# A change to a kernel

A Trainium2 kernel in Tile. Each change is traced through the code before it is run; then its result is given, and at the end why.

## The inputs

From the reference program:

~~~python
D_MODEL = 1024
BATCH = 1
SEQ = 512
DEPTH = 1
GRID_W = 64
CTX_LEN = 256
N_Q_HEADS = 8
N_KV_HEADS = 2
HEAD_DIM = 64
GROUP = N_Q_HEADS // N_KV_HEADS
ATTN_DIM = N_Q_HEADS * HEAD_DIM
KV_DIM = N_KV_HEADS * HEAD_DIM
CONV_DIM = D_MODEL - ATTN_DIM
MIX_DIM = ATTN_DIM + CONV_DIM
CONV_K = 3
OFF_K = ATTN_DIM
OFF_V = OFF_K + KV_DIM
OFF_B = OFF_V + KV_DIM
OFF_C = OFF_B + CONV_DIM
OFF_U = OFF_C + CONV_DIM
MIX_IN_DIM = OFF_U + CONV_DIM
D_FF = 2816
N_MOD = 9
ROPE_THETA = 10000.0
Q_BLOCK = 128
ATTN_SCALE = HEAD_DIM ** -0.5
EPS = 1e-6
CHUNK = 64
N_META = 16
DN_HEADS = 8
DN_DK = 128
DN_DV = 256
DN_CONV = 4
DN_QK = DN_HEADS * DN_DK
DN_V = DN_HEADS * DN_DV
SB_HEADS = 8
SB_DH = 128
SB_W = SB_HEADS * SB_DH
SB_BLOCK = 128
D_FF_2 = -(-8 * D_MODEL // (3 * 256)) * 256
PROJ_WIDTH = 2 * DN_QK + 2 * DN_V + 2 * DN_HEADS + 3 * SB_W + 2 * D_MODEL
RMS_EPS = 1e-6
L2_EPS = 1e-6
_drawn_inputs = setup_inputs
def setup_inputs(seed=0):
    out = dict(first_inputs(seed))
    for name, value in second_inputs(seed + 1).items():
        if name != "x":
            out[name + "_2"] = value
    return out
def setup_inputs(seed=0):
    import zlib
    import numpy as np
    out = dict(_drawn_inputs(seed))
    spreads = {}
    factors = {'norm_ffn1': 5.793,
     'q_norm': 8.0,
     'k_norm': 8.0,
     'attn_out_norm': 4.316,
     'conv_out_norm': 4.358,
     'norm_ffn2': 6.478,
     'norm_mix_gain_2': 4.062,
     'dn_out_norm_gain_2': 8.0,
     'sb_q_norm_gain_2': 27.492,
     'sb_k_norm_gain_2': 26.957,
     'norm_ffn_gain_2': 12.953}
    for name, (base, spread) in spreads.items():
        noise = np.random.default_rng([zlib.crc32(name.encode()), seed]).standard_normal(out[name].shape)
        drawn = base * np.exp(spread * noise) if base else spread * noise
        out[name] = __import__('jax').numpy.asarray(drawn.astype(out[name].dtype))
    for name, factor in factors.items():
        out[name] = (out[name] * factor).astype(out[name].dtype)
    return out
~~~

## The kernel

This version passes the check below. Parts that the changes do not touch are left out, as marked.

~~~python
import heapq
import itertools
from contextlib import ExitStack
import numpy as np
import concourse.bass as bass
import concourse.tile as tile
from concourse import mybir
F32 = mybir.dt.float32
F32R = mybir.dt.float32r
I32 = mybir.dt.int32
AF = mybir.ActivationFunctionType
ALU = mybir.AluOpType
AX = mybir.AxisListType
PSUM = bass.MemoryType.PSUM
P = 128
D = 1024
KD = 8
S = 512
C = 256
NM = 16
T = S + NM
NF = 22
# ... lines 23 to 103 left out
INS = ["xt", "ctxt", "metat", "vec", "cst", "rope", "eye", "wada", "w1i", "w1o", "wmi", "wmo", "w2i", "w2o",
       "win", "wab", "wbd", "wbs", "wo", "w3i", "w3o"]
class K:
# ... lines 107 to 112 left out
        self.V, self.A, self.T = tc.nc.vector, tc.nc.scalar, tc.nc.tensor
# ... lines 114 to 125 left out
    def tt(self, out, a, b, op):
        return self.V.tensor_tensor(out=out, in0=a, in1=b, op=op)
    def stt(self, out, a, s, b, op0, op1):
        return self.V.scalar_tensor_tensor(out=out, in0=a, scalar=s, in1=b, op0=op0, op1=op1)
# ... lines 130 to 133 left out
    def act(self, out, a, func, bias=0.0, scale=1.0, **kw):
        return self.A.activation(out=out, in_=a, func=func, bias=bias, scale=scale, **kw)
    def split(self, h, l, src):
        self.act(h, src, AF.Copy)
        self.tt(l, src, h.bitcast(F32), ALU.subtract)
    def wload(self, ap, n, pre=None):
        raw = self.perm.tile([P, 1024], F32, name="raw", tag="raw", bufs=3)
        if pre is not None:
            pre(raw)
        else:
            dst = raw[:, :n]
            if len(ap.shape) == 3 and ap.shape[1] * ap.shape[2] == n:
                dst = dst.rearrange("p (a b) -> p a b", b=ap.shape[2])
            self.nc.sync.dma_start(dst, ap)
        wh = self.perm.tile([P, 1024], F32R, name="wh", tag="wh", bufs=self.NW)
        wl = self.perm.tile([P, 1024], F32R, name="wl", tag="wl", bufs=self.NW)
        self.split(wh[:, :n], wl[:, :n], raw[:, :n])
        return wh, wl
    def run(self, jobs, bg=None, ahead=1, hold=()):
        loaded = {}
        def load(i):
            if i < len(jobs) and i not in loaded:
                with ExitStack() as es:
                    if i in hold:
                        for ins in self.last_r:
                            es.enter_context(self.tc.issue_after(ins.ins))
                    loaded[i] = [self.wload(*l) for l in jobs[i][0]]
        for i in range(len(jobs)):
            for j in range(i, i + ahead + 1):
                load(j)
            jobs[i][1](loaded.pop(i))
            if bg:
                bg(i)
    def mm3(self, out, w, y, start, stop):
        outs = out if isinstance(out, list) else [out]
        ys = y if isinstance(y, list) else [y]
        for i, (a, b) in enumerate(((0, 0), (0, 1), (1, 0))):
            for o, yy in zip(outs, ys):
                last = self.T.matmul(o, lhsT=w[a], rhs=yy[b], start=start and i == 0, stop=stop and i == 2)
        return last
    def later(self, steps, fn):
        heapq.heappush(self.events, (self.step + steps, next(self.order), fn))
    def tick(self, last):
        with self.tc.issue_after(last.ins):
# ... lines 178 to 182 left out
    def gemm(self, outs, ws, nk, ys, k0=0, start=True, stop=True):
        for k in range(nk):
            wh, wl = ws[k // 8]
            c = (k % 8) * P
            m = self.mm3(outs, (wh[:, c:c + P], wl[:, c:c + P]), ys(k0 + k), start and k == 0, stop and k == nk - 1)
# ... lines 188 to 190 left out
    def open_mm(self, bufs=2):
        self.es_mm.close()
        self.mmb = bufs
        self.pmm = self.es_mm.enter_context(self.tc.tile_pool(name="pmm", bufs=1, space=PSUM))
    def mmtile(self):
        return self.pmm.tile([P, 1024], F32, name="mm", tag="mm", bufs=self.mmb)
    def rsqrt(self, out, v, a):
        self.act(a, v, AF.Ln)
        self.act(out, a, AF.Exp, scale=-0.5)
        square = self.act(a, out, AF.Square)
        self.stt(v, v, -0.5, a, ALU.mult, ALU.mult)
        return square, self.stt(out, v, 1.5, out, ALU.add, ALU.mult)
    def rsqrt_small(self, out, v, a, b):
        self.ts(a.bitcast(I32), v.bitcast(I32), 1, ALU.logical_shift_right)
        self.ts(out.bitcast(I32), a.bitcast(I32), -1.0, ALU.mult, float(0x5F3759DF), ALU.add)
        for _ in range(3):
            self.tt(a, out, out, ALU.mult)
            self.stt(b, v, -0.5, a, ALU.mult, ALU.mult)
            self.stt(out, b, 1.5, out, ALU.add, ALU.mult)
    def pin(self, after):
        with self.tc.issue_after(after.ins):
            return self.A.preload_act_table_set(NEXP)
    def sq_add(self, f, src, lo, hi, pool, scale=1.0):
        if f == 0:
            self.act(self.acc[:, lo:hi], src, AF.Square, scale=scale)
        else:
            q = pool.tile([P, hi - lo], F32, name="sq", tag=f"sq{hi - lo}", bufs=2)
            self.act(q, src, AF.Square, scale=scale)
            self.tt(self.acc[:, lo:hi], self.acc[:, lo:hi], q, ALU.add)
    def r_from_acc(self, r, spans, pool, bank, n=D):
        v = pool.tile([P, 770], F32, name="rv", tag="tg", bufs=1 if pool.name == "m1" else 2)
        a = pool.tile([P, 770], F32, name="ra", tag="tu", bufs=2)
        for i, (ca, cr, k) in enumerate(spans):
            ps = bank()
            self.T.matmul(ps[:, :k], lhsT=self.cs("ones"), rhs=self.acc[:, ca:ca + k], start=True, stop=True)
            self.ts(v[:, cr:cr + k], ps[:, :k], 1.0 / n, ALU.mult, EPS, ALU.add)
            o = slice(cr, cr + k)
            self.last_r = self.rsqrt(r[:, o], v[:, o], a[:, o])
    def make_y(self, k, src, gain, dh, dl):
        self.act(dh, src, AF.Copy, scale=gain)
        self.stt(dl, src, gain, dh.bitcast(F32), ALU.mult, ALU.subtract)
    def ffn(self, kind, w_in, w_out, groups, pool, fin, bg=None, early=None, remade=None):
# ... lines 233 to 237 left out
        def ys(k):
            y, z = self.yh[k], self.yl[k]
            if kind == "A":
                return [(y[:, :512], z[:, :512]), (self.ych[k], self.ycl[k])]
            if kind == "B":
                return [(y[:, :256], z[:, :256]), (y[:, 256:514], z[:, 256:514])]
            return [(y[:, :512], z[:, :512])]
        def outs(ps):
            return {"A": [ps[:, :512], ps[:, 512:770]], "B": [ps[:, :256], ps[:, 512:770]], "C": [ps[:, :512]]}[kind]
        def scaled(ps, nm, more=False):
# ... lines 248 to 264 left out
        def gate2(f):
            def go(ws):
                ps = self.mmtile()
# ... lines 268 to 272 left out
        def up2(f, slot):
            def go(ws):
                ps = self.mmtile()
                self.gemm([ps[:, :512]], ws, KD, remade[1])
                t = pool.tile([P, wide], F32, name="tu", tag="tu", bufs=2)[:, :512]
                hh = pool.tile([P, n], F32R, name="hh", tag=f"hh{slot}")
                hl = pool.tile([P, n], F32R, name="hl", tag=f"hl{slot}")
                self.tt(t, ps[:, :512], gu.pop(f)[:, :512], ALU.mult)
                self.split(hh, hl, t)
                hid[f] = (hh, hl)
            return go
        def gate(f):
            def go(ws, ps=None):
                if ps is None:
                    ps = self.mmtile()
                    self.gemm(outs(ps), ws, KD, ys)
# ... lines 289 to 293 left out
        def up(f, slot):
            def go(ws, ps=None):
                if ps is None:
                    ps = self.mmtile()
                    self.gemm(outs(ps), ws, KD, ys)
                t = scaled(ps, "tu", ws is None)
                g = gu.pop(f)
                hh = pool.tile([P, n], F32R, name="hh", tag=f"hh{slot}")
                hl = pool.tile([P, n], F32R, name="hl", tag=f"hl{slot}")
                for c, o, w, b in parts:
                    if kind == "C":
                        self.tt(t[:, c:c + w], t[:, c:c + w], g[:, c:c + w], ALU.mult)
                    else:
                        self.stt(t[:, c:c + w], t[:, c:c + w], t[:, b:b + 1], g[:, c:c + w], ALU.add, ALU.mult)
                    self.split(hh[:, o:o + w], hl[:, o:o + w], t[:, c:c + w])
                hid[f] = (hh, hl)
            return go
        def out(grp, f, last):
            def go(ws):
                ps = self.mmtile()
                pieces = lambda k: [(hid[grp[k]][0][:, o:o + w], hid[grp[k]][1][:, o:o + w]) for o, _, w in halves]
                self.gemm([ps[:, c:c + w] for _, c, w in halves], ws, len(grp), pieces)
                fin(f, ps, last)
            return go
        jobs = []
        for gi, grp in enumerate(groups):
            for i, f in enumerate(grp):
                new = remade and len(jobs) >= remade[0]
                jobs.append(([(w_in[f], 1024)], (gate2 if new else gate)(f)))
                jobs.append(([(w_in[NF + f], 1024)], (up2 if new else up)(f, i)))
# ... lines 324 to 331 stand in the diff
        lo = [pool.tile([P, S], F32R, name=f"zl{k}", tag=f"zl{k}") for k in range(KD)]
        def one(k):
            t = pool.tile([P, S], F32, name="zt", tag="zt", bufs=2)
            self.tt(t, self.x[k], self.r[:, :S], ALU.mult)
            if shift is None:
                self.make_y(k, t, gain(k), hi[k], lo[k])
            else:
                self.ts(t, t, gain(k), ALU.mult, shift(k), ALU.add)
                self.split(hi[k], lo[k], t)
        def step(i):
            if 0 < i <= KD // 2:
                for k in (2 * i - 2, 2 * i - 1):
                    self.later(4 * (k % 2) + 1, lambda k=k: one(k))
        return step, lambda k: [(hi[k], lo[k])]
    def ada_dma(self, raw, m, k):
        return self.nc.sync.dma_start(raw, self.d["wada"][k * P:(k + 1) * P, m * D:(m + 1) * D])
    def ada_out(self, m, dst, src):
# ... lines 349 to 367 stand in the diff
                self.split(wh, wl, raws[h])
                for i, w in enumerate((wh, wl)):
                    self.T.matmul(ps[h][:4], lhsT=self.csr4[:, k, :], rhs=w, start=k == 0 and i == 0, stop=k == KD - 1 and i == 1)
            yield
# ... lines 372 to 378 stand in the diff
        for i, dst in enumerate((self.mx, self.mc)):
            self.ada_out(m, dst[:, m, :], t[:, :, i])
            self.tt(dst[:, m, :], dst[:, m, :], t[:, :, 2 + i], ALU.add)
    def ada_dve(self, m, pool, psum):
        n = 2 if m < 5 else 1
        acc = [pool.tile([P, 1024], F32, name="aacc", tag=f"aacc{i}", bufs=1) for i in range(n)]
        for k in range(KD):
            raw = pool.tile([P, 1024], F32, name="araw", tag="araw", bufs=2)
            self.ada_dma(raw, m, k)
            for i in range(n):
                c = self.csil[:, k, i:i + 1]
                if k == 0:
                    self.ts(acc[i], raw, c, ALU.mult)
                else:
                    self.stt(acc[i], raw, c, acc[i], ALU.mult, ALU.add)
            yield
        for i in range(n):
            dst = (self.mx, self.mc)[i]
            t = pool.tile([P, 1024], F32, name="atr", tag="araw", bufs=2)
# ... lines 398 to 404 stand in the diff
                self.tt(dst[sl, m, :], ps[sl, :32].rearrange("p (t q) -> p t q", q=4)[:, :, q],
                        self.vec("b_ada", m * 8, 8)[sl], ALU.add)
            yield
    def ffn1(self):
        tc, nc = self.tc, self.nc
        with ExitStack() as es:
            pool = es.enter_context(tc.tile_pool(name="f1", bufs=1, side="left", reuse_waits="tile"))
            psum = es.enter_context(tc.tile_pool(name="pf1", bufs=1, space=PSUM))
            self.ctx = [pool.tile([P, C], F32, name="ctx", tag=f"ctx{k}") for k in range(KD)]
            cs = pool.tile([P, 16], F32, name="cs")
            nc.sync.dma_start(self.vect, self.d["vec"])
            nc.sync.dma_start(self.cst[:, :P], self.d["cst"][:, :P])
            self.csil = pool.tile([P, 8, 2], F32, name="csil")
            cc = self.vec("c", 0, 16)
            self.pin(self.act(cs, cc, AF.Silu))
            self.V.tensor_copy(self.csil, cs.rearrange("p (c k) -> p k c", c=2))
            self.csr4 = pool.tile([P, 8, 4], F32R, name="csr4")
            self.split(self.csr4[:, :, :2], self.csr4[:, :, 2:], self.csil)
            def slots(k):
                wh = self.perm.tile([P, 1024], F32R, name="wh", tag="wh", bufs=self.NW)
                wl = self.perm.tile([P, 1024], F32R, name="wl", tag="wl", bufs=self.NW)
                return [(wh[:, h * 512:(h + 1) * 512], wl[:, h * 512:(h + 1) * 512]) for h in range(2)]
# ... lines 427 to 484 stand in the diff
                        for o, a, b, start, stop in pair if k == 0 else pair[::-1]:
                            self.T.matmul(o, lhsT=a, rhs=b, start=start, stop=stop)
                    post(None, p)
                for k in range(KD):
                    self.act(self.ych[k][:, :2], sh[:, k, 0].bitcast(F32), AF.Copy)
                    self.V.tensor_copy(self.ycl[k][:, :2], sh[:, k, 1].bitcast(F32))
                self.act(self.cstr[:, 0:P], self.cs("sl"), AF.Copy)
                self.act(self.cstr[:, P:2 * P], self.cs("ti"), AF.Copy)
                self.sel = pool.tile([P, P], F32, name="sel")
                nc.sync.dma_start(self.sel, self.d["cst"][:, NPERM + P:])
            g2 = pool.tile([P, 2, 8], F32, name="g2")
            g4 = pool.tile([P, 2, 8], F32, name="g4")
            def rest():
                for m in range(2, 9):
                    yield from self.ada_dve(m, pool, psum)
                    if m == 2:
                        self.ts(g2[:, 0], self.mx[:, 2, :], 0.5, ALU.mult)
                        self.ts(g2[:, 1], self.mc[:, 2, :], 0.5, ALU.mult)
                    if m == 4:
                        for i, mm in enumerate((self.mx, self.mc)):
                            self.stt(g4[:, i], mm[:, 4, :], 1.0, self.vec("norm_mix", 0, 8), ALU.add, ALU.mult)
            gen = rest()
            def bg(i):
                if i > 2:
                    next(gen, None)
            def fin(f, ps, last):
                self.stt(self.x[f], ps[:, 128:640], g2[:, 0, f:f + 1], self.x[f], ALU.mult, ALU.add)
                self.stt(self.ctx[f], ps[:, 640:896], g2[:, 1, f:f + 1], self.ctx[f], ALU.mult, ALU.add)
                if last:
                    self.dump("x1", f, self.x[f])
                    self.dump("c1", f, self.ctx[f])
                    self.make_y(f, self.x[f], g4[:, 0, f:f + 1], self.yh[f][:, :512], self.yl[f][:, :512])
                    self.make_y(f, self.ctx[f], g4[:, 1, f:f + 1], self.ych[f][:, 2:], self.ycl[f][:, 2:])
                    for i, m in ((0, self.mx), (1, self.mc)):
                        self.split(self.ych[f][:, i:i + 1], self.ycl[f][:, i:i + 1], m[:, 3, f:f + 1])
                        self.V.tensor_copy(self.yh[f][:, 512:514], self.ych[f][:, 0:2].bitcast(F32))
                        self.V.tensor_copy(self.yl[f][:, 512:514], self.ycl[f][:, 0:2].bitcast(F32))
                    self.sq_add(f, self.x[f], 0, 512, pool)
                    self.sq_add(f, self.ctx[f], 512, 768, pool)
            self.ffn("A", self.d["w1i"], self.d["w1o"], [list(range(0, 8)), list(range(8, 15)), list(range(15, 22))],
# ... lines 525 to 530 stand in the diff
        W = self.d["wmi"]
        with ExitStack() as es:
            pool = es.enter_context(tc.tile_pool(name="m1", bufs=1, side="left", reuse_waits="tile"))
            es_p = es.enter_context(ExitStack())
            psum = es_p.enter_context(tc.tile_pool(name="pm1", bufs=1, space=PSUM))
            tg = "s"
            rope = pool.tile([P, 2 * S], F32, name="rope")
            nc.sync.dma_start(rope, self.d["rope"])
            cos, sin = rope[:, :S], rope[:, S:]
            blk = pool.tile([P, P], F32, name="blk")
            nc.sync.dma_start(blk, self.d["cst"][:, NPERM:NPERM + P])
            bank = lambda: psum.tile([P, 512], F32, name=tg, tag=tg, bufs=2)
            self.r_from_acc(r, [(0, 0, 512), (512, 514, 256)], pool, bank)
# ... lines 544 to 552 left out
            def ysA(k):
                return [(self.yh[k][:, :512], self.yl[k][:, :512]), (self.ych[k], self.ycl[k])]
            def ysB(k):
                y, z = self.yh[k], self.yl[k]
                return [(y[:, :256], z[:, :256]), (y[:, 256:514], z[:, 256:514])]
            def kv_in(ws):
                ps = self.mmtile()
# ... lines 560 to 566 left out
            def x_in(ws, out):
                ps = self.mmtile()
# ... lines 569 to 573 left out
            def head_norm(o, n, gain):
# ... lines 575 to 577 left out
                for c in range(0, n, 512):
                    w = min(512, n - c)
                    ps = bank()
# ... lines 581 to 584 left out
                self.stt(o, o, gain, q[:, :n], ALU.mult, ALU.mult)
# ... lines 586 to 591 left out
            def job_k(ws):
# ... lines 593 to 595 left out
                for g in range(2):
                    a, b = slice(64 * g, 64 * g + 64), slice(64 - 64 * g, 128 - 64 * g)
                    for dst in (a, b):
                        self.act(ksh[g][dst], o[a], AF.Copy)
                    for dst in (a, b):
                        self.tt(ksl[g][dst], o[a], ksh[g][a].bitcast(F32), ALU.subtract)
            def job_v(ws):
                o = kv_in(ws)
                for c0, n in ((0, 4), (4, 2)):
                    ps = psum.tile([P, 512], F32, name="pt", tag="t", bufs=2)
                    for c in range(n):
                        self.T.transpose(ps[:, c * P:(c + 1) * P], o[:, (c0 + c) * P:(c0 + c + 1) * P], self.cs("ident"))
                    src = ps[:, :n * P].rearrange("p (c g d) -> p c g d", c=n, g=2)
                    for g in range(2):
                        self.split(vs[:, c0:c0 + n, g, 0:64], vs[:, c0:c0 + n, g, 64:128], src[:, :, g, :])
            def job_q(j):
                def go(ws):
# ... lines 613 to 616 left out
                    for e in range(2):
                        a, b = slice(64 * e, 64 * e + 64), slice(64 - 64 * e, 128 - 64 * e)
                        t = qs[2 * j + e]
                        self.act(t[a], o[a], AF.Copy)
                        self.tt(t[b], o[a], t[a].bitcast(F32), ALU.subtract)
                return go
            jobs = [([(W[4], 1024)], job_k), ([(W[5], 1024)], job_v)]
            jobs += [([(W[j], 1024)], job_q(j)) for j in range(4)]
            self.run(jobs)
            yc.close()
            es_p.close()
            self.open_mm()
            psum = es_p.enter_context(tc.tile_pool(name="pm2", bufs=1, space=PSUM))
            tg, ns2 = "t", 1
            p2 = es.enter_context(tc.tile_pool(name="m2", bufs=1, side="right", reuse_waits="tile"))
            def unit(h, half):
                g, e, j = h // 4, h % 2, h // 2
                pr = []
                for qt in range(2):
                    q0 = (half * 2 + qt) * P
                    lq = qs[h][:, q0:q0 + P]
                    sx = psum.tile([P, 1024], F32, name="sx", tag="s2", bufs=ns2)
                    for i, kk in enumerate((ksh[g], ksl[g])):
# ... lines 640 to 645 left out
                    self.act(pt, sx[:, :768], AF.Exp, bias=st[:, 2:3], scale=0.125, accum_out=st[:, 3:4])
                    self.V.reciprocal(st[:, 6:7], st[:, 3:4])
                    self.act(pt, pt, AF.Copy, scale=st[:, 6:7])
                    pr.append(pt)
                    yield
                pp = []
                for c in range(3):
                    ps = psum.tile([P, 512], F32, name="pt", tag="t", bufs=2)
# ... lines 654 to 660 left out
                    pp.append((h_, l_))
                yield
                ps = psum.tile([P, 512], F32, name="pt", tag="t", bufs=2)
# ... lines 664 to 668 left out
                self.act(tmp[:64], ps[64:, :256], AF.Copy)
                self.tt(at[j][64 * e:64 * e + 64, half * 256:half * 256 + 256], ps[:64, :256], tmp[:64], ALU.add)
                if e == 1 and half == 1:
                    self.dump("a", j, at[j])
                    self.make_y(j, at[j], self.vec("attn_out_norm", j), qs[2 * j], qs[2 * j + 1])
                    self.sq_add(j, at[j], 512, 1024, p2)
                yield
            def attention():
                act = []
                todo = [(h, half) for h in range(8) for half in range(2)]
                while todo or act:
                    if todo and len(act) < 3:
                        act.append(unit(*todo.pop(0)))
                    for u in list(act):
                        if next(u, "end") == "end":
                            act.remove(u)
                        yield
            gen = attention()
            def bg(i):
                for _ in range(5):
                    next(gen, None)
            hold = {}
            def job_in(nm, j):
                def go(ws):
                    t = p2.tile([P, 514], F32, name=nm, tag=nm, bufs=1) if nm != "cc" else pool.tile([P, 768], F32, name=nm, tag="to", bufs=2)
                    if nm == "cu":
# ... lines 695 to 702 left out
                        self.stt(sct[j], t[:, 1:513], w(1), sct[j], ALU.mult, ALU.add)
                        self.stt(sct[j], t[:, 2:514], w(2), sct[j], ALU.mult, ALU.add)
# ... lines 705 to 713 left out
            jobs = []
            for j in range(4):
                jobs += [([(W[10 + j], 1024)], job_in("cc", j)), ([(W[14 + j], 1024)], job_in("cu", j)),
                         ([(W[6 + j], 1024)], job_in("cb", j))]
            self.run(jobs, bg)
            g7 = pool.tile([P, 8], F32, name="g7")
            self.stt(g7, self.mx[:, 7, :], 1.0, self.vec("norm_ffn2", 0, 8), ALU.add, ALU.mult)
            def job_out(ops, f, last):
                def go(ws):
                    ps = self.mmtile()
                    self.gemm([ps[:, :512]], ws, 4, lambda k: [ops[k]])
                    t = pool.tile([P, 770], F32, name="tu", tag="tu", bufs=2)[:, :512]
                    self.tt(t, ps[:, :512], (ra if last else rc)[:, :512], ALU.mult)
                    self.stt(self.x[f], t, self.mx[:, 5, f:f + 1], self.x[f], ALU.mult, ALU.add)
                    if last:
                        self.dump("x2", f, self.x[f])
                        self.make_y(f, self.x[f], g7[:, f:f + 1], self.yh[f][:, :512], self.yl[f][:, :512])
                        for i in range(2):
                            self.split(self.yh[f][:, 512 + i:513 + i], self.yl[f][:, 512 + i:513 + i], self.mx[:, 6, f:f + 1])
# ... lines 733 to 735 left out
            co = [(self.yh[j][:, :512], self.yl[j][:, :512]) for j in range(4)]
            for j in range(4):
                self.make_y(j, sct[j], self.vec("conv_out_norm", j), *co[j])
            rc = pool.tile([P, 770], F32, name="to", tag="to", bufs=2)
            self.r_from_acc(rc, [(0, 0, 256), (256, 256, 256)], pool, bank, n=512)
            ao = [(qs[2 * j], qs[2 * j + 1]) for j in range(4)]
            ra = pool.tile([P, 770], F32, name="to", tag="to", bufs=2)
            def finish(ws):
                for _ in gen:
                    pass
                self.r_from_acc(ra, [(512, 0, 512)], pool, bank, n=512)
            jobs = [([(wo[f, :, 4:8, :], 512)], job_out(co, f, False)) for f in range(KD)]
            jobs.insert(7, ([], finish))
            jobs += [([(wo[f, :, 0:4, :], 512)], job_out(ao, f, True)) for f in range(KD)]
            self.run(jobs, bg)
            self.r_from_acc(self.r, [(0, 0, 256), (256, 256, 256)], pool, bank)
    def ffn2(self):
        tc, nc = self.tc, self.nc
        with ExitStack() as es:
            pool = es.enter_context(tc.tile_pool(name="f2", bufs=1, side="left", reuse_waits="tile"))
# ... lines 756 to 780 left out
    def mixer2(self, upto):
        tc, nc, d = self.tc, self.nc, self.d
        es = ExitStack()
        with es:
            b2 = es.enter_context(tc.tile_pool(name="b2", bufs=1, side="left", reuse_waits="tile"))
# ... lines 786 to 793 left out
            po = es_o.enter_context(tc.tile_pool(name="osb", bufs=1, side="left", reuse_waits="tile"))
            osb = [(po.tile([P, S], F32R, name="oh", tag=f"oh{h}"), po.tile([P, S], F32R, name="ol", tag=f"ol{h}")) for h in range(8)]
            es_1 = es.enter_context(ExitStack())
            p1 = es_1.enter_context(tc.tile_pool(name="p1", bufs=1, side="right", reuse_waits="tile"))
            self.es_mm.close()
            q1 = es_1.enter_context(tc.tile_pool(name="q1", bufs=1, space=PSUM))
# ... lines 800 to 916 left out
            def job_k(h):
                def go(ws):
                    ps = mT()
                    self.gemm([ps[:, :264], ps[:, 512:776]], ws, KD, ysT)
                    src = v2(ps)[:, :, :264]
                    hh = p1.tile([P, T], F32R, name="kh", tag="kh", bufs=2)
                    hl = p1.tile([P, T], F32R, name="kl", tag="kl", bufs=2)
# ... lines 924 to 940 left out
            def job_q(h):
                def go(ws):
# ... lines 943 to 947 left out
                    def norm():
# ... lines 949 to 954 left out
                        hh = p1.tile([P, S], F32R, name="qh", tag="qh", bufs=2)
                        hl = p1.tile([P, S], F32R, name="ql", tag="ql", bufs=2)
# ... lines 957 to 983 left out
            def sb_head(h):
                hd = heads.pop(h)
                (qh, ql), (kh, kl), rk = hd["q"], hd["k"], hd["rk"]
                acc = {}
# ... lines 988 to 1006 left out
                def second(j, m, c0, ls, lkh, lkl):
                    if j == 4:
                        acc["suf"] = q1.tile([P, 512], F32, name="suf", tag="suf")
# ... lines 1010 to 1013 left out
                def third(j, m, c0, ls, lkh, lkl):
# ... lines 1015 to 1020 left out
                    wh = p1.tile([P, 512], F32R, name="wh", tag="wh", bufs=2)[:m, c0:]
                    wl = p1.tile([P, 512], F32R, name="wl", tag="wl", bufs=2)[:m, c0:]
# ... lines 1023 to 1026 left out
                def fourth(j, m, c0, *_):
                    if j == 4:
                        acc["pv"] = q1.tile([P, 512], F32, name="pv", tag="pv")
# ... lines 1030 to 1054 left out
            jobs = []
# ... lines 1056 to 1084 left out
            def free_osb():
                es_o.close()
                pb.append(es.enter_context(tc.tile_pool(name="bd", bufs=1, side="left", reuse_waits="tile")))
# ... lines 1088 to 1098 left out
            def last(f, ps):
# ... lines 1100 to 1103 left out
                mgh.append(pb[0].tile([P, S], F32R, name="mgh", tag=f"bd{f}"))
                mgl.append(b2.tile([P, S], F32R, name="mgl", tag=f"ms{f}"))
# ... lines 1106 to 1109 left out
            pg = es.enter_context(tc.tile_pool(name="mg", bufs=1, side="left", reuse_waits="tile"))
# ... lines 1111 to 1122 left out
    def delta(self, es, eg, gl, kdl, beta, g5, bd, first, free, tail, last):
        tc, nc, d = self.tc, self.nc, self.d
        dl = es.enter_context(tc.tile_pool(name="dl", bufs=1, side="right", reuse_waits="tile"))
# ... lines 1126 to 1130 left out
        def bank(tag="d"):
            return qd.tile([P, 512], F32, name=tag, tag=tag, bufs=2)
        def tile_(tag, n, bufs=1, dt=F32):
            pool = self.dl2 if tag[:2] in ("og", "sz") else dl
            return pool.tile([P, n], dt, name=tag, tag=tag, bufs=bufs)
        def free_osb(ws):
            free()
            self.dl2 = es.enter_context(tc.tile_pool(name="dl2", bufs=1, side="left", reuse_waits="tile"))
# ... lines 1139 to 1177 left out
        def prep(h):
# ... lines 1179 to 1245 left out
            ps = bank()
            for c in range(4):
                self.T.matmul(ps[:, c * P:(c + 1) * P], lhsT=ch(kt, c), rhs=ch(qt, c, 0), start=True, stop=True)
            ps2 = bank()
# ... lines 1250 to 1259 left out
            for j in range(31):
                w, n = min(j + 1, 8), 31 - j
                self.tt(t3[:, :n, :w], l3[:, j + 1:, j:j + 1].to_broadcast([68, n, w]), x3[:, j:j + 1, :w].to_broadcast([68, n, w]), ALU.mult)
                self.tt(x3[:, j + 1:, :w], x3[:, j + 1:, :w], t3[:, :n, :w], ALU.subtract)
                if j % 8 == 7:
                    yield
            XQ = tile_("xt", 256)
# ... lines 1267 to 1279 left out
        def inverse(h):
# ... lines 1281 to 1286 left out
            ps = bank()
            for c in range(4):
                self.T.transpose(c_(ps, c), c_(XT, c), idn)
            self.act(X, ps, AF.Copy)
            self.tt(m3(M), m3(L), bc(cs("m5")), ALU.mult)
            ps = bank()
            for c in range(4):
                self.T.matmul(c_(ps, c), lhsT=c_(M, c), rhs=c_(XT, c), start=True, stop=True)
            self.act(t1, ps, AF.Copy)
            yield
            ps = bank()
# ... lines 1298 to 1300 left out
            self.tt(XT, XT, ps, ALU.subtract)
            yield
            ps, ps2 = bank(), bank()
            for c in range(4):
                self.T.matmul(c_(ps, c), lhsT=c_(M, c), rhs=c_(XT, c), start=True, stop=True)
            self.act(t1, ps, AF.Copy)
            for c in range(4):
                self.T.transpose(c_(ps2, c), c_(XT, c), idn)
            self.act(X, ps2, AF.Copy)
            ps = bank()
            for c in range(4):
                self.T.matmul(c_(ps, c), lhsT=c_(X, c), rhs=c_(t1, c), start=True, stop=True)
            self.tt(XT, XT, ps, ALU.subtract)
            yield
        def values(h, half):
            s = st[h]
            co, vt = s["co"], s[f"v{half}"]
            if half == 0:
                s.update(vb=tile_("vb", 1024), vbm=tile_("vbm", 256))
            vb, vbm = s["vb"], s["vbm"]
            ps, psm = bank("e"), bank("e")
# ... lines 1322 to 1324 left out
            for c in range(4):
                self.act(vb[:, c * 256 + half * P:c * 256 + (half + 1) * P], ps[:, c * P:(c + 1) * P], AF.Copy, scale=co[:, c:c + 1])
            self.act(vbm[:16, half * P:(half + 1) * P], psm[:16, :P], AF.Copy, scale=co[:16, 4:5])
        def scan(h):
# ... lines 1329 to 1331 left out
            ps = bank("e")
            self.T.matmul(ps[:16, :256], lhsT=s["XTm"][:16, :16], rhs=s["vbm"][:16], start=True, stop=True)
            vn = tile_("vn", 256, 2)
            self.act(vn[:16], ps[:16, :256], AF.Copy)
            ps = bank("e")
            self.T.matmul(ps[:, :256], lhsT=s["kdm"][:16], rhs=vn[:16], start=True, stop=True)
            S0 = tile_("S", 256, 2)
            self.act(S0, ps[:, :256], AF.Copy)
# ... lines 1340 to 1342 left out
            for c in range(4):
                ps = bank("e")
# ... lines 1345 to 1347 left out
                self.stt(vi, ps[:, :256], co[:, 10 + c:11 + c], vb[:, c * 256:(c + 1) * 256], ALU.mult, ALU.add)
                oq = tile_("oq", 256, 2)
                self.act(oq, ps[:, 256:], AF.Copy, scale=co[:, 18 + c:19 + c])
                yield
                ps = bank("e")
                self.T.matmul(ps[:, :256], lhsT=ch(XT, c, 0), rhs=vi, start=True, stop=True)
                vn = tile_("vn", 256, 2)
                self.act(vn, ps[:, :256], AF.Copy)
                yield
                ps = bank("e")
                if c < 3:
                    self.T.matmul(ps[:, 256:], lhsT=ch(kd, c, 0), rhs=vn, start=True, stop=True)
                    S1 = tile_("S", 256, 2)
                    self.stt(S1, S0, gl[:, c, h:h + 1], ps[:, 256:], ALU.mult, ALU.add)
# ... lines 1362 to 1364 left out
                self.stt(oc, ps[:, :256], co[:, 14 + c:15 + c], oq, ALU.mult, ALU.add)
# ... lines 1366 to 1376 left out
        def gated(h):
            s = st[h]
            og = []
            for half in range(2):
                ps = bank("e")
                for c in range(4):
                    self.T.transpose(ps[:, c * P:(c + 1) * P], s["o"][:, c * 256 + half * P:c * 256 + (half + 1) * P], idn)
                z = s[f"z{half}"]
                self.stt(z, ps, self.vec("dn_out_norm_gain_2", half), z, ALU.mult, ALU.mult)
                self.dump("og", 2 * h + half, z)
                gh, gl_ = tile_(f"ogh{half}", S, 1, F32R), tile_(f"ogl{half}", S, 1, F32R)
                self.split(gh, gl_, z)
                og.append((gh, gl_))
            s["og"] = og
        def job_b(h, part):
            def go(ws):
                (wh, wl), og = ws[0], st[h]["og"]
                for j in range(4):
                    f = 4 * part + j
                    if j % 2 == 0:
                        pair = self.mmtile()
                    ps = pair[:, j % 2 * 512:j % 2 * 512 + 512]
                    for i in range(2):
                        c = i * 512 + j * P
                        self.mm3([ps], (wh[:, c:c + P], wl[:, c:c + P]), [og[i]], i == 0, i == 1)
                    if h == 0:
                        self.act(bd[f], ps, AF.Copy)
                    elif h < 7:
                        self.tt(bd[f], bd[f], ps, ALU.add)
                    else:
                        last(f, ps)
            return go
        def step(gen):
            return ([], lambda ws: [None for _ in gen()])
        def w_b(h, part):
            return d["wbd"][2 * h:2 * h + 2, :, part * 512:(part + 1) * 512].rearrange("i p c -> p i c")
# ... lines 1413 to 1419 left out
        jobs = kq(0) + [step(lambda: prep(0))] + vv(0) + first[:4] + [step(lambda: inverse(0)), step(lambda: scan(0))]
        jobs += first[4:] + [([], free_osb)]
        for h in range(1, 10):
            g, b = h - 1, h - 2
            bj = [([(w_b(b, i), 1024)], job_b(b, i)) for i in range(2)] if 0 <= b else []
            if h == 9:
                jobs += bj
                continue
            if h < 8:
                jobs += kq(h) + [step(lambda h=h: prep(h))]
            zj = [([(Wn[32 + 2 * g + i], 1024)], job_z(g, i)) for i in range(2)]
            if g > 0:
                jobs += [step(lambda g=g: inverse(g))] + vv(g) + zj[:1] + [step(lambda g=g: scan(g))]
            else:
                jobs += zj[:1]
            jobs += bj[:1] + zj[1:] + bj[1:]
            jobs += [([], lambda ws, g=g: gated(g))]
            if h == 8:
                jobs += tail
        self.run(jobs, ahead=2)
    def ffn3(self):
        tc, nc = self.tc, self.nc
        with ExitStack() as es:
            pool = es.enter_context(tc.tile_pool(name="f3", bufs=1, side="left", reuse_waits="tile"))
# ... lines 1444 to 1446 left out
            pad = pool.tile([P, 32], F32, name="pad2")
            nc.vector.memset(pad[:, :1], 0.0)
            psum = es.enter_context(tc.tile_pool(name="pf3", bufs=1, space=PSUM))
            self.r_from_acc(self.r, [(0, 0, 512)], pool, lambda: psum.tile([P, 512], F32, name="sb"))
            def fin(f, ps, last):
                self.tt(self.x[f], self.x[f], ps[:, :512], ALU.add)
                if last:
                    nc.sync.dma_start(self.d["out"][f], self.x[f])
            self.ffn("C", self.d["w3i"], self.d["w3o"], [list(range(0, 8)), list(range(8, 15)), list(range(15, 22))], pool, fin,
                     bg=step, remade=(7, y))
    def body(self, upto=9):
        tc, nc = self.tc, self.nc
# ... lines 1459 to 1465 stand in the diff
            self.cstr = perm.tile([P, 2 * P], F32R, name="cstr")
            self.x = [perm.tile([P, S], F32, name=f"x{k}", tag=f"x{k}") for k in range(KD)]
            self.mx = perm.tile([P, 9, 8], F32, name="mx")
            self.yh = [perm.tile([P, T], F32R, name=f"yh{k}", tag=f"yh{k}") for k in range(KD)]
            self.yl = [perm.tile([P, T], F32R, name=f"yl{k}", tag=f"yl{k}") for k in range(KD)]
            self.mc = perm.tile([P, 5, 8], F32, name="mc")
            self.acc = perm.tile([P, 2 * S], F32, name="acc")
            self.r = perm.tile([P, 2 + S + C], F32, name="r")
            self.last_silu = None
            yc = es.enter_context(ExitStack())
            pyc = yc.enter_context(tc.tile_pool(name="yc", bufs=1, side="right", reuse_waits="tile"))
            self.ych = [pyc.tile([P, 2 + C], F32R, name=f"ych{k}", tag=f"ych{k}") for k in range(KD)]
            self.ycl = [pyc.tile([P, 2 + C], F32R, name=f"ycl{k}", tag=f"ycl{k}") for k in range(KD)]
# ... lines 1479 to 1482 left out
            with tc.issue_after(pre.ins):
# ... lines 1484 to 1490 left out
            with tc.issue_after(pre.ins):
# ... lines 1492 to 1507 left out
~~~

## The check

Each version is built for the chip and then run in the instruction-level simulator with its race detector on. The run must end, and the outputs must be finite and agree with the reference within bounds. A version can fail by a data race, a semaphore race, a deadlock, NaN or inf, wrong values, a read of memory that it has not written, or a refusal by the build. The simulator fills memory that was never written with NaN and refuses most reads of bytes that still belong to an earlier tile. Tile gives a tile its slot at its first write; tiles of one tag take their slots in the order in which the code first writes them, while other ready work may be reordered; a deadlock over slots is found when the kernel is built.

## Change 1, to the kernel above

~~~diff
--- before.py
+++ after.py
@@ -324,8 +324,8 @@
             for f in range(KD):
                 jobs.append(([(w_out[f, :, grp[0]:grp[-1] + 1, :], len(grp) * P)], out(grp, f, gi == len(groups) - 1)))
         if early:
-            early(jobs[0][1], jobs[1][1])
-            jobs = jobs[2:]
+            early([j[1] for j in jobs[:3]])
+            jobs = jobs[3:]
         self.run(jobs, bg, hold=() if early else (3,))
     def remake(self, pool, gain, shift):
         hi = [pool.tile([P, S], F32R, name=f"zh{k}", tag=f"zh{k}") for k in range(KD)]
@@ -349,19 +349,20 @@
         self.tt(dst, src, self.vec("b_ada", m * 8, 8), ALU.add)
     def ada_raw(self, m, k, pool):
         src = self.d["wada"][k * P:(k + 1) * P, m * D:(m + 1) * D]
-        if m == 0 and k < 4:
-            raw = [pool.tile([P, 768], F32, name="hr", tag=f"{q}{k}")[:, :512] for q in ("hh", "hl")]
+        if k < 4 if m == 0 else k > 4:
+            i = k if m == 0 else k - 1
+            raw = [pool.tile([P, 768], F32, name="hr", tag=f"{q}{i}")[:, :512] for q in ("hh", "hl")]
             for h in range(2):
-                self.nc.sync.dma_start(raw[h], src[:, h * 512:(h + 1) * 512])
+                self.last_load = self.nc.sync.dma_start(raw[h], src[:, h * 512:(h + 1) * 512])
             return raw
-        if k < 6 if m == 0 else k % 5 < 3:
+        if k < 6 if m == 0 else k < 3:
             raw = self.perm.tile([P, 1024], F32, name="raw", tag="raw", bufs=3)
         else:
             raw = pool.tile([P, 1024], F32, name="araw", tag="araw", bufs=2)
         self.last_load = self.nc.sync.dma_start(raw, src)
         return [raw[:, :512], raw[:, 512:]]
     def ada_pe(self, m, pool, psum, halves):
-        ps = [psum.tile([P, 512], F32, name="ap", tag="b0", bufs=2) for _ in range(2)]
+        ps = [psum.tile([P, 512], F32, name="ap", tag="b", bufs=2) for _ in range(2)]
         for k in range(KD):
             raws = self.ada_raw(m, k, pool)
             for h, (wh, wl) in enumerate(halves(k)):
@@ -372,7 +373,7 @@
         row = pool.tile([P, 1024], F32, name="row", tag="araw", bufs=2)
         self.act(row[:4, :512], ps[0][:4], AF.Copy)
         self.V.tensor_copy(row[:4, 512:], ps[1][:4])
-        tp = psum.tile([P, 512], F32, name="sb", tag="b1", bufs=2)
+        tp = psum.tile([P, 512], F32, name="sb", tag="b", bufs=2)
         t = tp[:, :32].rearrange("p (f c) -> p f c", c=4)
         for f in range(KD):
             self.T.transpose(t[:, f, :], row[:4, f * P:(f + 1) * P], self.cs("ident")[:4, :4])
@@ -398,7 +399,7 @@
             self.V.transpose(t, acc[i])
             rd = pool.tile([P, 32], F32, name="ard", tag="ard", bufs=2)
             self.V.tensor_reduce(out=rd, in_=t.rearrange("p (b j) -> p b j", j=32), axis=AX.X, op=ALU.add)
-            ps = psum.tile([P, 512], F32, name="aps", tag="b0", bufs=2)
+            ps = psum.tile([P, 512], F32, name="aps", tag="b", bufs=2)
             self.T.matmul(ps[:, :32], lhsT=self.sel, rhs=rd, start=True, stop=True)
             for q in range(4):
                 sl = slice(32 * q, 32 * q + 32)
@@ -427,58 +428,100 @@
             def spare(k):
                 i = 4 + 2 * (k % 2)
                 return [tuple(pool.tile([P, 768], F32R, name=q, tag=f"{q}{i + h}")[:, :512] for q in ("hh", "hl")) for h in range(2)]
-            def after_last(ap):
-                last = self.last_load
-                def dma(raw):
-                    with tc.issue_after(last.ins):
-                        nc.sync.dma_start(raw, ap)
-                return dma
+            def in_order(dst, ap):
+                with tc.issue_after(self.last_load.ins):
+                    self.last_load = nc.sync.dma_start(dst, ap)
             nc.vector.memset(self.r[:, 512:514], 1.0)
             for _ in self.ada_pe(1, pool, psum, slots):
                 pass
-            w = [None, None]
-            w[0] = self.wload(None, 1024, after_last(self.d["w1i"][0]))
-            with tc.issue_after(self.last_load.ins):
-                for k in range(KD):
-                    nc.sync.dma_start(self.x[k], self.d["xt"][k])
-                    nc.sync.dma_start(self.ctx[k], self.d["ctxt"][k])
-            w[1] = self.wload(None, 1024, after_last(self.d["w1i"][NF]))
+            raws = []
+            def load_w(f):
+                raws.append(self.perm.tile([P, 1024], F32, name="raw", tag="raw", bufs=3))
+                in_order(raws[-1], self.d["w1i"][f])
+            for k in range(KD):
+                in_order(self.x[k], self.d["xt"][k])
+                in_order(self.ctx[k], self.d["ctxt"][k])
+                if k in (0, 3):
+                    load_w((0, NF)[k // 3])
             ga = pool.tile([P, 2, 8], F32, name="ga")
             self.stt(ga[:, 0], self.mx[:, 1, :], 1.0, self.vec("norm_ffn1", 0, 8), ALU.add, ALU.mult)
             self.stt(ga[:, 1], self.mc[:, 1, :], 1.0, self.vec("norm_ffn1", 0, 8), ALU.add, ALU.mult)
+            def part(k, src, i, dh, dl):
+                self.act(dh, src, AF.Copy, scale=ga[:, i, k:k + 1])
+                return self.stt(dl, src, ga[:, i, k:k + 1], dh.bitcast(F32), ALU.mult, ALU.subtract)
+            ylo = []
             for k in range(KD):
-                self.make_y(k, self.x[k], ga[:, 0, k:k + 1], self.yh[k][:, :512], self.yl[k][:, :512])
-                self.make_y(k, self.ctx[k], ga[:, 1, k:k + 1], self.ych[k][:, 2:], self.ycl[k][:, 2:])
+                part(k, self.x[k], 0, self.yh[k][:, :512], self.yl[k][:, :512])
+                ylo.append(part(k, self.ctx[k], 1, self.ych[k][:, 2:], self.ycl[k][:, 2:]))
+            w = []
+            def split_w(lo_after):
+                raw = raws[len(w)]
+                wh = self.perm.tile([P, 1024], F32R, name="wh", tag="wh", bufs=self.NW)
+                wl = self.perm.tile([P, 1024], F32R, name="wl", tag="wl", bufs=self.NW)
+                self.act(wh, raw, AF.Copy)
+                with tc.issue_after(lo_after.ins):
+                    self.tt(wl, raw, wh.bitcast(F32), ALU.subtract)
+                w.append((wh, wl))
+            split_w(ylo[3])
             nc.sync.dma_start(self.cst[:, P:], self.d["cst"][:, P:NPERM])
-            def early(gate, up):
+            def early(posts):
                 ys = lambda k: [(self.yh[k][:, :512], self.yl[k][:, :512]), (self.ych[k][:, 2:], self.ycl[k][:, 2:])]
                 ps = [self.mmtile(), self.mmtile()]
-                outs = [[p[:, :512], p[:, 514:770]] for p in ps]
                 two = lambda p: p[:, 508:1024].rearrange("p (a b) -> p a b", b=258)[:, :, 4:6]
                 gen = self.ada_pe(0, pool, psum, spare)
+                def passes(i, k, which, start=False, stop=False):
+                    for q, (a, b) in enumerate(which):
+                        for c, y in zip((slice(0, 512), slice(514, 770)), ys(k)):
+                            last = self.T.matmul(ps[i][:, c], lhsT=w[i][a][:, k * P:(k + 1) * P], rhs=y[b], start=start and q == 0, stop=stop and q == len(which) - 1)
+                    return last
                 for k in range(KD):
-                    self.mm3(outs[0], (w[0][0][:, k * P:(k + 1) * P], w[0][1][:, k * P:(k + 1) * P]), ys(k), k == 0, k == KD - 1)
+                    passes(0, k, ((0, 0), (0, 1)), start=k == 0)
                 for k in range(KD):
-                    if k < 5:
-                        self.mm3(outs[1], (w[1][0][:, k * P:(k + 1) * P], w[1][1][:, k * P:(k + 1) * P]), ys(k), k == 0, False)
-                    next(gen)
-                    for j in range(2 * k, min(2 * k + 2, KD)):
+                    passes(0, k, ((1, 0),), stop=k == KD - 1)
+                split_w(ylo[7])
+                squares = []
+                def square(j):
+                    with ExitStack() as es:
+                        es.enter_context(tc.issue_after(ylo[-1].ins))
                         q = self.acc if j == 0 else pool.tile([P, 770], F32, name="sq", tag="tg" if j % 2 else "tu", bufs=2)
                         self.act(q[:, :512], self.x[j], AF.Square)
                         self.act(q[:, 512:768], self.ctx[j], AF.Square)
                         if j:
-                            nc.gpsimd.tensor_tensor(out=self.acc[:, :768], in0=self.acc[:, :768], in1=q[:, :768], op=ALU.add)
-                    if k == KD - 2:
-                        bank = lambda: psum.tile([P, 512], F32, name="sb", tag="b1", bufs=2)
-                        self.r_from_acc(self.r, [(0, 0, 512), (512, 514, 256)], pool, bank)
-                for k in range(5, KD):
-                    self.mm3(outs[1], (w[1][0][:, k * P:(k + 1) * P], w[1][1][:, k * P:(k + 1) * P]), ys(k), False, k == KD - 1)
+                            self.tt(self.acc[:, :768], self.acc[:, :768], q[:, :768], ALU.add)
+                def mod(k):
+                    next(gen)
+                    square(k)
+                three = ((0, 0), (0, 1), (1, 0))
+                passes(1, 0, three, start=True)
+                for k in range(KD):
+                    if k:
+                        passes(1, k, three, stop=k == KD - 1)
+                    if k % 2 or k == 6:
+                        mod(len(squares))
+                        squares.append(k)
+                    if k == 4:
+                        load_w(1)
+                        split_w(ylo[-1])
+                ps.append(self.mmtile())
+                def half(c, y, k, mods=()):
+                    for q, (a, b) in enumerate(three):
+                        self.T.matmul(ps[2][:, c], lhsT=w[2][a][:, k * P:(k + 1) * P], rhs=y[b], start=k == 0 and q == 0, stop=k == KD - 1 and q == 2)
+                for k in range(KD):
+                    half(slice(0, 512), ys(k)[0], k)
+                    if k in (1, 4, 6):
+                        mod(len(squares))
+                        squares.append(k)
+                bank = lambda: ps[2][:, 512:]
+                self.r_from_acc(self.r, [(0, 0, 512)], pool, bank)
                 for _ in gen:
                     pass
+                self.r_from_acc(self.r, [(512, 514, 256)], pool, bank)
+                for k in range(KD):
+                    half(slice(514, 770), ys(k)[1], k)
                 sh = pool.tile([P, 8, 2, 2], F32R, name="sh")
                 for i, m in ((0, self.mx), (1, self.mc)):
                     self.split(sh[:, :, 0, i], sh[:, :, 1, i], m[:, 0, :])
-                for p, (wh, wl), post in zip(ps, w, (gate, up)):
+                for p, (wh, wl), post in zip(ps, w, posts):
                     for k in range(KD):
                         c = slice(k * P, (k + 1) * P)
                         pair = [(two(p), wh[:, c], sh[:, k], k == 0, k == KD - 1), (p[:, 512:514], wl[:, c], sh[:, k, 0], False, False)]
@@ -525,6 +568,7 @@
                      pool, fin, bg, early)
             for _ in gen:
                 pass
+        self.open_mm()
     def mixer1(self, yc):
         tc, nc = self.tc, self.nc
         r = self.r
@@ -1459,7 +1503,7 @@
         with ExitStack() as es:
             perm = self.perm = es.enter_context(tc.tile_pool(name="perm", bufs=1, side="left", reuse_waits="tile"))
             self.es_mm = es.enter_context(ExitStack())
-            self.open_mm()
+            self.open_mm(3)
             self.NW = 3
             self.vect = perm.tile([P, NV], F32, name="vec")
             self.cst = perm.tile([P, NPERM], F32, name="cst")
~~~

### Trace

1. Hunks in order.
 - `ffn`: `early` gets three posts and `jobs = jobs[3:]`.
 - `ada_raw`: tags `hh/hl` 4..6 now serve m=1, k=5..7.
 - `ada_pe`, its transpose and `ada_dve`: PSUM tags `b0`/`b1` merge into `b`, bufs=2.
 - `ffn1`: chained DMAs `in_order`, `load_w`, `part`, `split_w`, and a rewritten `early` with a third mm tile, `ps[2]`. Squares are now added on VectorE.
 - `open_mm()` after ffn1's block, and `open_mm(3)` in `body`.

2. PSUM space. An mm tile is 1024 × 4 B = 4096 B, two banks. Three take 6 banks and `b` takes 2, so 8 of 8. After ffn1, `pf1` closes with its ExitStack, then `open_mm()` returns to 4 banks, which leaves 4 for mixer1's `s` and `t`. It fits.

3. Tag `b` order: does a third tile starve? In ada_pe(1), `ps[0]` and `ps[1]` fill both slots. `tp` is written by transposes of `row`, after both copies have read them, so a slot is free. ada_pe(0) takes the slot of the old `ps[1]`, then that of `tp` after `ada_out` and the adds. While it holds both, `r_from_acc` uses `bank = lambda: ps[2][:, 512:]` and asks for no `b` slot. Closed by that line.

4. Tags in `ada_raw`. m=1: k=0..2 `raw`, 3..4 `araw`, 5..7 `hh/hl` 4,5,6. m=0: k=0..3 `hh/hl` 0..3, 4..5 `raw`, 6..7 `araw`. `spare` takes 4..7, after m=1's raws, which `split` has consumed. The order of `raw` is m1 k0,k1,k2, w0, wNF, w1, m0 k4,k5. m0 k4 waits for w0's slot, which `split_w(ylo[3])` frees from loads already chained. There is no cycle over `raw`, since every `issue_after` points at an instruction traced earlier, and the splits that free a slot are traced before the load that takes it.

5. Weights. `raws` holds f=0, NF, 1, matching gate(0), up(0), gate(1). `split_w` takes `raws[len(w)]`: 0, 1, 2. Three `wh`/`wl` slots are live with NW=3, and ada_pe(0) uses `spare`, not `wh`. The next `wload` for up(1) waits for w[0], last read by the shift matmuls in `early`. No shortage.

6. Accumulation. `ps[0]`: start at k=0, q=0; stop on the (1,0) pass at k=7. `ps[1]`: start at `passes(1, 0, three, start=True)`, stop at k=7. `ps[2]` low bank: k=0..7. Its high bank takes two `ones` matmuls with start=True, each read by `self.ts` before the next write; then `half(slice(514, 770), ...)` starts again over 256 columns. Columns 512:514 receive sums, but `two(p)` overwrites them with start at k=0. That clears bits, not data, as the Trainium skill's PSUM page states for `first_mm`, and 514:770 is complete by then. Sound.

7. Does the generator get eight steps? Mods come at k=1,3,5,6,7 (five) and k=1,4,6 (three), so `mod(0)`..`mod(7)`. All eight squares enter `acc` before `r_from_acc`. `for _ in gen` finishes ada_pe(0), so `mx[:, 0]` exists before `sh`. The squares' add runs on VectorE with SBUF operands, which is legal.

8. Job numbering after `jobs = jobs[3:]`. Group 0 has f=0..7, so 16 gate/up jobs, then the eight out jobs. Before the change, two were dropped: gate/up at 0..13, first out at 14. Now three are dropped: gate/up at 0..12, first out at 13. What depends on this index? `bg` does: `if i > 2: next(gen, None)`, and it is unchanged.

9. Where is `g2` written? In `rest()`, after `yield from self.ada_dve(2, ...)`. For m=2, n=2: the k loop yields 8 times, and the `for i in range(n)` loop yields once per trip, 2 more, so 10 yields. The 10th `next` stops at the last yield; the 11th resumes and executes `self.ts(g2[:, 0], ...)` and `self.ts(g2[:, 1], ...)`.

10. Counting `next` calls. `run` executes `jobs[i][1](...)` and then `bg(i)`. Old version: bg(3)..bg(13) is 11 calls before job 14, so `g2` is written just in time, with zero margin. New version: bg(3)..bg(12) is 10 calls before job 13. The 11th call is bg(13), after job 13.

11. What does job 13 read? `out(grp, 0, False)` ends in `fin(f, ps, last)`, called directly, which executes `self.stt(self.x[f], ps[:, 128:640], g2[:, 0, f:f + 1], ...)` and the same for `ctx` with `g2[:, 1, ...]`. At that point no instruction has written `g2`. Could another writer exist? `g2 = pool.tile(...)` is made just before `rest`, and its two `ts` lines are the only printed writers. `early` does not touch it, and `gen` in ffn1 is advanced only by `bg` and the final drain. Tile derives dependencies from traced order, so the later write becomes a write after the read and cannot supply the value.

12. Other late values. `g4` is needed only when `last` is set, far later: its write falls on the 31st `next`, at bg(33). The final group's outs start at 24 + 22 − 3 = 43 plus 14, i.e. 57. Safe. `mx[:, 2]` itself is complete at the 9th step, but `fin` uses `g2`.

13. Weighing. The banks, slots and accumulation groups hold. The one fault is certain on every schedule: fin(0) reads columns of `g2` with no earlier write. That read meets never-written bytes, or a tile with no slot yet, before any NaN reaches an output. The forecast is a read of unwritten memory; the less likely form is a NaN report or a build refusal over the same read.

Verdict before the run: it reads memory that it has not written, or goes out of bounds (chance of passing: 4 in 100).

### Result

The version read memory that it had not written, or went out of bounds.

~~~text
RuntimeError: Attempt to read data for sbuf tensor g2_316 (id: 97) accessed memory that's uninitialized
~~~

## Trying a fix

Steps 8 to 11 found this: `g2_316` is the tile `g2`, read by `fin` at job 13 after ten `next` calls. A repair can supply the eleventh call by bg(12). Starting `bg` one index earlier does so and keeps three posts in `early`.

~~~diff
--- before.py
+++ after.py
@@ -549,5 +549,5 @@
             gen = rest()
             def bg(i):
-                if i > 2:
+                if i > 1:
                     next(gen, None)
             def fin(f, ps, last):
~~~

Calls bg(2) to bg(12) make eleven, so both `ts` writes of `g2` precede the first out job. Job 2 is still up(2), the job after which the passing kernel began, so the order against gate and up is restored. `g4` comes at bg(32), far before the last group. No tile or bank is added. The risk left is a race or another fault in the code that the stopped run had not reached. Chance of passing: 85 in 100.

The patched version passed the check.

The run confirms that eleven calls before job 13 are enough. The patch cures the fault by starting `bg` one index earlier and keeps the whole change. The margin is zero calls, as in the passing kernel, so dropping another job would bring the fault back. The new `early` ran only as a whole, and nothing was run on a chip.

## Why change 1 failed

The deciding rule comes from the code: a generator's instructions enter the program only when `next` reaches them, and Tile derives dependencies from that order. Before the change, `jobs[2:]` put the first `out` job at 14, just behind the eleventh call. A chip would be harmed too (not run): `fin(0)` would scale its update of `self.x[0]` and `self.ctx[0]` by whatever bytes the slot held.

The trace in hindsight. Steps 8 to 11 decided it, and their counts hold. In the failing version the `g4` write falls on the 31st `next`, at `bg(33)`; in the patched version it falls at `bg(32)`, still well before job 57.

The result settles the form left open in step 13: the simulator reports the read of the allocated tensor itself, neither a NaN nor a build refusal. The patched version keeps the new banks, tags, weight slots and accumulation groups, and its run showed no fault in them in the simulator; that settles nothing about the chip. The trace named no second fault, and none appeared.

To carry over. When a change removes jobs from a list whose index also advances a background generator, count the `next` calls made before the first job that reads the generator's result, against the yields before its write. Here the passing margin was zero calls, so dropping one more job broke it.
